# Layer-1 window attention: softmax normalisation moved onto the probabilities, and the value product computed feature-major

A Trainium2 kernel in Tile, reviewed for correctness before it was run.

## The reference

~~~python
import jax, jax.numpy as jnp
from jax import lax
import numpy as np
D_MODEL = 1024
BATCH = 1
SEQ = 1024
DEPTH = 2
DEC_BATCH = 1
DEC_SEQ = 32
PAST_LEN = 256
CHUNK = 64
N_A_LAYERS = DEPTH // 2
N_B_LAYERS = DEPTH - N_A_LAYERS
A_EXPAND = 128
A_HEADS = D_MODEL // A_EXPAND
A_DK = A_EXPAND
A_DV = D_MODEL // A_HEADS
B_HEAD_DIM = 64
B_Q_HEADS = D_MODEL // B_HEAD_DIM
B_KV_HEADS = 4
B_GROUP = B_Q_HEADS // B_KV_HEADS
WINDOW = 128
WIN_CHUNKS = WINDOW // CHUNK
D_FF = -(-8 * D_MODEL // (3 * 256)) * 256
ROPE_THETA = 10000.0
NORM_EPS = 1e-6
kernel_name = "hgrn2_yoco_swa_sink_stream_step"
F32 = jnp.float32
def rms_norm(x, w):
    xf = x.astype(F32)
    y = xf * lax.rsqrt(jnp.mean(xf * xf, axis=-1, keepdims=True) + NORM_EPS)
    return (y * w.astype(F32)).astype(x.dtype)
def rope(x, pos):
    half = x.shape[-1] // 2
    inv = ROPE_THETA ** (-jnp.arange(half, dtype=F32) / half)
    ang = pos.astype(F32)[:, None] * inv[None, :]
    cos = jnp.cos(ang)[:, None, :]
    sin = jnp.sin(ang)[:, None, :]
    xf = x.astype(F32)
    x1, x2 = xf[..., :half], xf[..., half:]
    return jnp.concatenate([x1 * cos - x2 * sin, x2 * cos + x1 * sin], axis=-1).astype(x.dtype)
def hgrn2_block(S, blk):
    q, k, v, lf = blk
    L = q.shape[1]
    b = jnp.cumsum(lf, axis=1)
    o_inter = jnp.einsum('blhk,bhkv->blhv', q * jnp.exp(b), S)
    causal = jnp.tril(jnp.ones((L, L), dtype=bool))
    e = b[:, :, None] - b[:, None, :]
    decay = jnp.exp(jnp.where(causal[None, :, :, None, None], e, -jnp.inf))
    scores = jnp.einsum('btshk,bshk->bhts', decay * q[:, :, None], k)
    o_intra = jnp.einsum('bhts,bshv->bthv', scores, v)
    b_last = b[:, -1]
    S_new = jnp.exp(b_last)[..., None] * S + jnp.einsum(
        'bshk,bshv->bhkv', k * jnp.exp(b_last[:, None] - b), v)
    return S_new, o_inter + o_intra
def hgrn2_scan(q, k, v, lf, S0, block_len):
    B, T = q.shape[:2]
    n = T // block_len
    def split(a):
        return a.reshape(B, n, block_len, *a.shape[2:]).swapaxes(0, 1)
    S, o = lax.scan(hgrn2_block, S0, (split(q), split(k), split(v), split(lf)))
    o = o.swapaxes(0, 1).reshape(B, T, A_HEADS, A_DV)
    return o, S
def hgrn2_mixer(h, w_in, lb, g_norm, w_out, S0, block_len):
    B, T, _ = h.shape
    q, f, i, g = jnp.split(h @ w_in, 4, axis=-1)
    lbf = lb.astype(F32)
    forget = lbf + (1.0 - lbf) * jax.nn.sigmoid(f.astype(F32))
    lf = jnp.log(forget)
    inp = 1.0 - forget
    shp = (B, T, A_HEADS, A_DK)
    o, S = hgrn2_scan(jax.nn.silu(q.astype(F32)).reshape(shp), inp.reshape(shp),
                      i.astype(F32).reshape(B, T, A_HEADS, A_DV), lf.reshape(shp),
                      S0.astype(F32), block_len)
    o = rms_norm(o, g_norm) * jax.nn.silu(g.astype(F32)).reshape(B, T, A_HEADS, A_DV)
    return o.reshape(B, T, D_MODEL).astype(h.dtype) @ w_out, S
def sink_attention(q, k, v, sinks, valid):
    s = jnp.einsum('bnqkgd,bnskd->bnkgqs', q.astype(F32), k.astype(F32)) * (B_HEAD_DIM ** -0.5)
    s = jnp.where(valid[None, :, None, None, None, :], s, -jnp.inf)
    sink = sinks.astype(F32).reshape(1, 1, B_KV_HEADS, B_GROUP, 1, 1)
    m = jnp.maximum(jnp.max(s, axis=-1, keepdims=True), sink)
    p = jnp.exp(s - m)
    denom = jnp.sum(p, axis=-1, keepdims=True) + jnp.exp(sink - m)
    return jnp.einsum('bnkgqs,bnskd->bnqkgd', p / denom, v.astype(F32))
def window_attention_prompt(q, k, v, sinks):
    B, T = q.shape[:2]
    n = T // CHUNK
    qb = q.reshape(B, n, CHUNK, B_KV_HEADS, B_GROUP, B_HEAD_DIM)
    def band(a):
        ap = jnp.pad(a, ((0, 0), (WIN_CHUNKS * CHUNK, 0), (0, 0), (0, 0)))
        ap = ap.reshape(B, n + WIN_CHUNKS, CHUNK, B_KV_HEADS, B_HEAD_DIM)
        return jnp.concatenate([ap[:, j:j + n] for j in range(WIN_CHUNKS + 1)], axis=2)
    key_pos = (jnp.arange(n)[:, None] - WIN_CHUNKS) * CHUNK + jnp.arange((WIN_CHUNKS + 1) * CHUNK)[None, :]
    o = sink_attention(qb, band(k), band(v), sinks, key_pos >= 0)
    return o.reshape(B, T, B_Q_HEADS * B_HEAD_DIM)
def window_attention_sample(q, k_all, v_all, sinks):
    B, T = q.shape[:2]
    Lk = k_all.shape[1]
    o = sink_attention(q.reshape(B, 1, T, B_KV_HEADS, B_GROUP, B_HEAD_DIM),
                       k_all[:, None], v_all[:, None], sinks, jnp.ones((1, Lk), dtype=bool))
    return o.reshape(B, T, B_Q_HEADS * B_HEAD_DIM)
def run_trunk(x, pos, hgrn_state, cache_k, cache_v, block_len,
              norm_mix_pre, norm_mix_post, norm_ffn_pre, norm_ffn_post, w_ffn_in, w_ffn_out,
              w_a_in, a_lower_bound, a_out_norm, w_a_out, kv_norm, w_kv, w_b_q, b_sinks, w_b_out):
    B, T, _ = x.shape
    lower = jnp.cumsum(jax.nn.softmax(a_lower_bound.astype(F32), axis=0), axis=0)
    new_states = []
    k_attn = v_attn = None
    for layer in range(DEPTH):
        h = rms_norm(x, norm_mix_pre[layer])
        if layer < N_A_LAYERS:
            mix, S = hgrn2_mixer(h, w_a_in[layer], lower[layer], a_out_norm[layer], w_a_out[layer],
                                 hgrn_state[layer], block_len)
            new_states.append(S.astype(x.dtype))
        else:
            if layer == N_A_LAYERS:
                k, v = jnp.split(rms_norm(x, kv_norm) @ w_kv, 2, axis=-1)
                k = rope(k.reshape(B, T, B_KV_HEADS, B_HEAD_DIM), pos)
                v = v.reshape(B, T, B_KV_HEADS, B_HEAD_DIM)
                if cache_k is None:
                    k_attn, v_attn = k, v
                else:
                    k_attn = jnp.concatenate([cache_k.astype(k.dtype), k], axis=1)
                    v_attn = jnp.concatenate([cache_v.astype(v.dtype), v], axis=1)
            j = layer - N_A_LAYERS
            q = rope((h @ w_b_q[j]).reshape(B, T, B_Q_HEADS, B_HEAD_DIM), pos)
            if cache_k is None:
                o = window_attention_prompt(q, k_attn, v_attn, b_sinks[j])
            else:
                o = window_attention_sample(q, k_attn, v_attn, b_sinks[j])
            mix = o.astype(x.dtype) @ w_b_out[j]
        x = x + rms_norm(mix, norm_mix_post[layer])
        hf = rms_norm(x, norm_ffn_pre[layer])
        a, b = jnp.split(hf @ w_ffn_in[layer], 2, axis=-1)
        x = x + rms_norm((jax.nn.silu(a) * b) @ w_ffn_out[layer], norm_ffn_post[layer])
    return x, jnp.stack(new_states), k_attn[:, -WINDOW:], v_attn[:, -WINDOW:]
def setup_inputs(seed: int = 0) -> dict:
    key = jax.random.key(seed)
    ks = jax.random.split(key, 24)
    nrm = jax.random.normal
    D = D_MODEL
    QW = B_Q_HEADS * B_HEAD_DIM
    KVW = B_KV_HEADS * B_HEAD_DIM
    return {
        "x_prompt": nrm(ks[0], (BATCH, SEQ, D), F32),
        "x_sample": nrm(ks[1], (DEC_BATCH, DEC_SEQ, D), F32),
        "state_hgrn": 0.5 * nrm(ks[2], (N_A_LAYERS, DEC_BATCH, A_HEADS, A_DK, A_DV), F32),
        "cache_k": nrm(ks[3], (DEC_BATCH, WINDOW, B_KV_HEADS, B_HEAD_DIM), F32),
        "cache_v": nrm(ks[4], (DEC_BATCH, WINDOW, B_KV_HEADS, B_HEAD_DIM), F32),
        "norm_mix_pre": 1.0 + 0.05 * nrm(ks[5], (DEPTH, D), F32),
        "norm_mix_post": 1.0 + 0.05 * nrm(ks[6], (DEPTH, D), F32),
        "norm_ffn_pre": 1.0 + 0.05 * nrm(ks[7], (DEPTH, D), F32),
        "norm_ffn_post": 1.0 + 0.05 * nrm(ks[8], (DEPTH, D), F32),
        "w_ffn_in": nrm(ks[9], (DEPTH, D, 2 * D_FF), F32) * D ** -0.5,
        "w_ffn_out": nrm(ks[10], (DEPTH, D_FF, D), F32) * D_FF ** -0.5,
        "w_a_in": nrm(ks[11], (N_A_LAYERS, D, 4 * D), F32) * D ** -0.5,
        "a_lower_bound": 0.1 * nrm(ks[12], (DEPTH, D), F32),
        "a_out_norm": 1.0 + 0.05 * nrm(ks[13], (N_A_LAYERS, A_HEADS, A_DV), F32),
        "w_a_out": nrm(ks[14], (N_A_LAYERS, D, D), F32) * D ** -0.5,
        "kv_norm": 1.0 + 0.05 * nrm(ks[15], (D,), F32),
        "w_kv": nrm(ks[16], (D, 2 * KVW), F32) * D ** -0.5,
        "w_b_q": nrm(ks[17], (N_B_LAYERS, D, QW), F32) * D ** -0.5,
        "b_sinks": 0.5 * nrm(ks[18], (N_B_LAYERS, B_Q_HEADS), F32),
        "w_b_out": nrm(ks[19], (N_B_LAYERS, QW, D), F32) * QW ** -0.5,
    }
def reference(x_prompt, x_sample, state_hgrn, cache_k, cache_v,
              norm_mix_pre, norm_mix_post, norm_ffn_pre, norm_ffn_post, w_ffn_in, w_ffn_out,
              w_a_in, a_lower_bound, a_out_norm, w_a_out, kv_norm, w_kv, w_b_q, b_sinks, w_b_out):
    weights = (norm_mix_pre, norm_mix_post, norm_ffn_pre, norm_ffn_post, w_ffn_in, w_ffn_out,
               w_a_in, a_lower_bound, a_out_norm, w_a_out, kv_norm, w_kv, w_b_q, b_sinks, w_b_out)
    Bp, Tp, _ = x_prompt.shape
    Ts = x_sample.shape[1]
    pos_prompt = jnp.arange(Tp)
    pos_sample = PAST_LEN + jnp.arange(Ts)
    zero_state = jnp.zeros((N_A_LAYERS, Bp, A_HEADS, A_DK, A_DV), x_prompt.dtype)
    y_prompt, st_p, k_p, v_p = run_trunk(x_prompt, pos_prompt, zero_state, None, None, CHUNK, *weights)
    y_sample, st_s, k_s, v_s = run_trunk(x_sample, pos_sample, state_hgrn, cache_k, cache_v, Ts, *weights)
    return (y_prompt, y_sample, st_p, st_s, k_p, v_p, k_s, v_s)
_drawn_inputs = setup_inputs
def setup_inputs(seed=0):
    import zlib
    import numpy as np
    out = dict(_drawn_inputs(seed))
    spreads = {}
    factors = {'b_sinks': 8.0}
    for name, (base, spread) in spreads.items():
        noise = np.random.default_rng([zlib.crc32(name.encode()), seed]).standard_normal(out[name].shape)
        drawn = base * np.exp(spread * noise) if base else spread * noise
        out[name] = __import__('jax').numpy.asarray(drawn.astype(out[name].dtype))
    for name, factor in factors.items():
        out[name] = (out[name] * factor).astype(out[name].dtype)
    return out
~~~

## The kernel before

This version passed the check below.

Parts that the change does not touch are left out, as marked.

~~~python
import numpy as np
from contextlib import ExitStack, nullcontext
import concourse.bass as bass
import concourse.bacc as bacc
import concourse.tile as tile
from concourse import bass_utils, mybir
F32 = mybir.dt.float32
F32R = mybir.dt.float32r
BF16 = mybir.dt.bfloat16
I32 = mybir.dt.int32
U8 = mybir.dt.uint8
AF = mybir.ActivationFunctionType
ALU = mybir.AluOpType
AX = mybir.AxisListType
PSUM = bass.MemoryType.PSUM
D = 1024
KT = 8
NP = 1024
NS = 32
NT = NP + NS
BL = [(0, 384), (384, 384), (768, 288)]
NB = 3
EPS = 1e-6
NF = 22
FBLK = [2, 4, 4, 4, 4, 4]
NEG = -1.0e38
PV = {n: 8 * i for i, n in enumerate(
# ... lines 28 to 47 left out
def build(nc, tc, I, O):
    ctx = ExitStack()
    mult, add, sub, mn = ALU.mult, ALU.add, ALU.subtract, ALU.min
    cp = ctx.enter_context(tc.tile_pool(name="cp", bufs=1))
    xp = ctx.enter_context(tc.tile_pool(name="xp", bufs=1))
    tp = ctx.enter_context(tc.tile_pool(name="tp", bufs=1))
    pm = ctx.enter_context(tc.tile_pool(name="pm", bufs=4, space=PSUM))
    wp = ctx.enter_context(tc.tile_pool(name="wp", bufs=1))
    def pool(name, side="left"):
        p = tc.tile_pool(name=name, bufs=1, reuse_waits="tile", side=side)
# ... lines 58 to 60 left out
    def tt(tag, bufs):
        return tp.tile([128, 384], F32, tag=tag, name=tag, bufs=bufs)
    def mmps():
        return pm.tile([128, 512], F32, tag="mm", name="mm")
    def tmp(bufs=4):
        return tp.tile([128, 384], F32, tag="tmp", name="tmp", bufs=bufs)
    def wunit(src, scale=None, pieces=1):
        st = wp.tile([128, 1024], F32, tag="wst", name="wst", bufs=2)
# ... lines 69 to 71 left out
        wh = wp.tile([128, 1024], F32R, tag="wh", name="wh", bufs=4)
        wl = wp.tile([128, 1024], F32R, tag="wl", name="wl", bufs=4)
# ... lines 74 to 87 left out
    ident = cp.tile([128, 128], F32, name="ident")
    pv = cp.tile([128, 96], F32, name="pv")
    nc.sync.dma_start(pv, I["pv"])
    ones = cp.tile([128, 128], F32, name="ones")
# ... lines 92 to 120 left out
    def newton(dst, ss, n, cnt, wtag):
        v = tp.tile([128, n], F32, tag=wtag + "v", name="nv", bufs=2)
        t = tp.tile([128, n], F32, tag=wtag + "t", name="nt", bufs=2)
# ... lines 124 to 156 left out
    def newx(b):
        W = BL[b][1]
        xh = xp.tile([128, KT, W], F32R, tag=f"xh{b}", name=f"xh{b}")
        xl = xp.tile([128, KT, W], F32R, tag=f"xl{b}", name=f"xl{b}")
        return xh, xl
    def put_x(b, k, src, xs, wname):
        W = BL[b][1]
# ... lines 164 to 170 left out
    def postnorm(b, mix, acc, w2, xold, wnext, spill, yout, done, more=None, fine=False):
        W = BL[b][1]
# ... lines 173 to 181 left out
        r2 = tp.tile([128, 3], F32, tag="r2", name="r2", bufs=2)
# ... lines 183 to 203 left out
        if yout is None:
            done(xs, None, None)
            yield
            r = cp.tile([128, 3], F32, tag=f"rt{b}", name=f"rt{b}")
            rstd(nacc, r)
            yield
            rb = cp.tile([128, W], F32, tag=f"rb{b}", name=f"rb{b}")
            rbcast(rb, r, W)
            done(xs, r, rb)
    def ffn(L, nx, post, wmix, w2, xold, wnext, spill, yout, res):
# ... lines 214 to 216 left out
        def fin_half(j, b, half):
            if j not in wu:
                wu[j] = wpair(I[f"wfi{L}"], j)
            if j not in gs:
                gs[j] = (gp.tile([128, NT], F32R, tag="gh", name="gh", bufs=5),
                         gp.tile([128, NT], F32R, tag="gl", name="gl", bufs=5))
            W = BL[b][1]
# ... lines 224 to 257 left out
        mix = mp.tile([128, KT, NT], F32, tag="mix", name="mix")
# ... lines 259 to 285 left out
        def step(b):
            if b not in ts:
# ... lines 288 to 290 left out
                ts[b] = postnorm(b, mix[:, :, c0:c0 + W], accs[b], w2, xold[b], wnext,
                                 None if spill is None else spill[b], None if yout is None else yout[b], done,
                                 lambda: mp.tile([128, 384], F32, tag="xo", name="xo", bufs=3))
# ... lines 294 to 329 left out
    V, KE = nc.vector, nc.gpsimd
    xs, rts, rbs = [None] * NB, [None] * NB, [None] * NB
    lb = cp.tile([128, 8], F32, name="lb")
    oml = cp.tile([128, 8], F32, name="oml")
    l0, l1 = pv[:, PV["lb0"]:PV["lb0"] + 8], pv[:, PV["lb1"]:PV["lb1"] + 8]
    mx = cp.tile([128, 8], F32, name="mx")
    e0 = cp.tile([128, 8], F32, name="e0")
    e1 = cp.tile([128, 8], F32, name="e1")
# ... lines 338 to 350 left out
    def outproj(b, arr, pre, w2, xold, wnext, spill, fine=False):
        W = BL[b][1]
        oh, ol = os[b]
        mix = mbs[b].tile([128, KT, 384], F32, tag="mixb", name="mixb", bufs=1)
        acc = newacc(b)
        for k in range(KT):
# ... lines 357 to 359 left out
            mm_fm(ps, W, units, (k % 2) * 128, lambda q: oh[:, q, :], lambda q: ol[:, q, :])
            nc.scalar.copy(mix[:, k, :W], ps[:, :W])
            sq_acc(acc, W, mix[:, k, :W], k == 0)
            yield
# ... lines 364 to 369 left out
    with tc.tile_pool(name="hp", bufs=1) as hp, \
            tc.tile_pool(name="hps", bufs=1, space=PSUM) as hps:
        def ht(tag, bufs=2):
            return hp.tile([128, 384], F32, tag=tag, name=tag, bufs=bufs)
        def xload(b, mid=None):
            W = BL[b][1]
            xs[b] = newx(b)
            acc = newacc(b)
            if b < 2:
                xa = mb.tile([128, KT, 384], F32, tag="mixb", name="mixb", bufs=1)
# ... lines 380 to 392 left out
            r = rts[b] = cp.tile([128, 3], F32, tag=f"rt{b}", name=f"rt{b}")
            rstd(acc, r, hps.tile([128, 512], F32, tag="po", name="po", bufs=1) if b == 0 else None)
            yield
            rb = rbs[b] = cp.tile([128, W], F32, tag=f"rb{b}", name=f"rb{b}")
            rbcast(rb, r, W, hps.tile([128, 512], F32, tag="hs", name="hs", bufs=1) if b == 0 else None)
        xl0 = xload(0, lambda: first_units.append(wunit(I["wfq"][1])))
        next(xl0)
        nc.sync.dma_start(ident, I["ident"])
        msk = hp.tile([128, 224], U8, name="msk")
        mf = tmp()
        nc.sync.dma_start(mf[:, :224], I["msk"])
        nc.vector.tensor_copy(msk, mf[:, :224])
        NAT = 2
        ats = [hp.tile([128, 3, 128], F32, name=f"at{i}") for i in range(NAT)]
        at32s = [hp.tile([128, 3, 32], F32, name=f"at32_{i}") for i in range(NAT)]
# ... lines 408 to 411 left out
        state = [hp.tile([128, 128], F32, name=f"state{h}") for h in range(8)]
        def vproj(p, b):
            units = wpair(I["wi"], p)
            W = BL[b][1]
            vt = vts[p, b] = hp.tile([128, 3, 256], F32, tag="vt", name="vt", bufs=2)
            for jl in range(3):
                rows = min(128, W - jl * 128)
                ps = mmps()
                mm_tm(ps, rows, units, xs[b][0], xs[b][1], jl * 128)
                yield
                nc.scalar.activation(vt[:rows, jl, :], ps[:rows, :256], AF.Copy, scale=rts[b][:rows, jl:jl + 1])
        v0 = vproj(0, 0)
        def gproj(p, b):
            units = wpair(I["wg"], p)
            W = BL[b][1]
            ro = hp.tile([128, 6], F32, tag="ro", name="ro", bufs=2)
            newton(ro, ssq[p, b], 6, 128, "n6")
            for jl in range(3):
                rows = min(128, W - jl * 128)
                ps = mmps()
                mm_tm(ps, rows, units, xs[b][0], xs[b][1], jl * 128)
                sg = hp.tile([128, 256], F32, tag="sg", name="sg", bufs=2)
# ... lines 434 to 440 left out
        def stage_a(c, h, b):
            W = BL[b][1]
# ... lines 443 to 448 left out
            c["XX"] = XX = hp.tile([128, 96, 10], F32, tag="XX", name="XX", bufs=2)
            if Wp > W:
                nc.gpsimd.memset(Ft[:, W:Wp], 1.0)
                nc.gpsimd.memset(XX[:, W // 4:Wp // 4, 0:4], 0.0)
            pf = mmps()
            mm_fm(pf, W, units, 0, lambda k: xh[:, k, :], lambda k: xl[:, k, :])
            yield
            pq_ = mmps()
            mm_fm(pq_, W, units, 128, lambda k: xh[:, k, :], lambda k: xl[:, k, :])
            if h == b == 0:
# ... lines 459 to 462 left out
            t = tmp()
            V.tensor_tensor(t[:, :W], pf[:, :W], rb[:, :W], mult)
            nc.scalar.activation(t[:, :W], t[:, :W], AF.Sigmoid)
            V.tensor_scalar(Ft[:, :W], t[:, :W], oml[:, h:h + 1], lb[:, h:h + 1], mult, add)
# ... lines 467 to 473 left out
        def stage_b(c):
# ... lines 475 to 477 left out
            c["YY"] = YY = hp.tile([128, 24, 28], F32, tag="YY", name="YY", bufs=1)
            c["ZZ"] = ZZ = hp.tile([128, 6, 112], F32, tag="ZZ", name="ZZ", bufs=1)
            c["K4"], c["K16"], c["K64"], c["Q64"] = K4, K16, K64, Q64 = ht("K4"), ht("K16", 1), ht("K64"), ht("Q64")
            SF = hp.tile([128, 96, 2], F32, tag="SF", name="SF", bufs=1)
            D4 = hp.tile([128, 96], F32, tag="D4", name="D4", bufs=1)
            D16 = hp.tile([128, 24], F32, tag="D16", name="D16", bufs=1)
            c["D64"] = D64 = hp.tile([128, 6], F32, tag="D64", name="D64", bufs=2)
# ... lines 485 to 488 left out
            X = XX[:, :W4]
# ... lines 490 to 492 left out
            Y = YY[:, :W16]
            Xv = X.rearrange("p (a b) x -> p a b x", b=4)
            Fw = Ft[:, :Wp].rearrange("p (a b i) -> p a b i", b=4, i=4)
            for i, ix in enumerate((0, 4, 7, 9)):
                V.tensor_tensor(Y[:, :, i:16:4], Xv[:, :, :, ix], Fw[:, :, :, 0], mult)
            suffix(Fv, W4)
            Kv = Kt[:, :Wp].rearrange("p (g i) -> p g i", i=4)
            K4v = K4[:, :Wp].rearrange("p (g i) -> p g i", i=4)
            nc.scalar.copy(K4v[:, :, 3], Kv[:, :, 3])
            KE.tensor_tensor(K4v[:, :, 2], Kv[:, :, 2], Fv[:, :, 3], mult)
            KE.tensor_tensor(D4[:, :W4], Fv[:, :, 0], SF[:, :W4, 0], mult)
            KE.tensor_tensor(K4v[:, :, 0:2], Kv[:, :, 0:2], SF[:, :W4], mult)
            def level(n, u, Dt, src, q_out, k_in, k_out, D_out):
                Dv = Dt.rearrange("p (g i) -> p g i", i=4)
                V.tensor_tensor(src[:, :, 4 * u:6 * u].rearrange("p a (b i) -> p a b i", i=u),
                                src[:, :, 2 * u:4 * u].rearrange("p a (b i) -> p a b i", i=u),
                                Dv[:, :, 1:3].unsqueeze(3).broadcast_to([128, n, 2, u]), mult)
                o, s = q_out(0, src[:, :, 0:u])
                nc.scalar.copy(o, s)
                for bb, off in ((1, u), (2, 4 * u)):
                    o, s = q_out(bb, src[:, :, off:off + u])
                    d = q_out(bb, Dv[:, :, 0:1].broadcast_to([128, n, u]))[1]
                    V.tensor_tensor(o, s, d, mult)
                V.tensor_tensor(src[:, :, 6 * u:7 * u], src[:, :, 5 * u:6 * u],
                                Dv[:, :, 1:2].broadcast_to([128, n, u]), mult)
                o, s = q_out(3, src[:, :, 6 * u:7 * u])
                V.tensor_tensor(o, s, q_out(3, Dv[:, :, 0:1].broadcast_to([128, n, u]))[1], mult)
                suffix(Dv, n)
                ki = k_in.rearrange("p (a b i) -> p a b i", b=4, i=u)
                ko = k_out.rearrange("p (a b i) -> p a b i", b=4, i=u)
                KE.tensor_tensor(D_out, Dv[:, :, 0], SF[:, :n, 0], mult)
                nc.scalar.copy(ko[:, :, 3], ki[:, :, 3])
                KE.tensor_tensor(ko[:, :, 2], ki[:, :, 2], Dv[:, :, 3:4].broadcast_to([128, n, u]), mult)
                KE.tensor_tensor(ko[:, :, 0:2], ki[:, :, 0:2],
                                 SF[:, :n].unsqueeze(3).broadcast_to([128, n, 2, u]), mult)
            Z = ZZ[:, :G]
            Zq = Z[:, :, 0:64].rearrange("p g (c b i) -> p g c b i", c=4, b=4)
# ... lines 530 to 535 left out
        def masked(at, at32, pa, pb, rows, q0, n):
            qs = slice(q0, q0 + n)
            def mask(off, g, x, x0, x1):
                m = msk[:rows, off:off + g * x].rearrange("p (g x) -> p g x", x=x)[:, :, x0:x1]
                return m.unsqueeze(1).broadcast_to([rows, n, g, x1 - x0])
            a = at32[:rows, qs].rearrange("p q (g i) -> p q g i", i=4)
            d = pa[:rows, qs, 0:80].rearrange("p q (g x) -> p q g x", x=10)
            for (o0, x0, x1) in ((0, 0, 4), (1, 4, 7), (2, 7, 9), (3, 9, 10)):
                V.copy_predicated(a[:, :, :, o0:4], mask(0, 8, 10, x0, x1), d[:, :, :, x0:x1])
            a = at32[:rows, qs].rearrange("p q (g i) -> p q g i", i=16)
            d = pa[:rows, qs, 80:128].rearrange("p q (g x) -> p q g x", x=24)
            for (o0, x0, x1) in ((4, 0, 12), (8, 12, 20), (12, 20, 24)):
                V.copy_predicated(a[:, :, :, o0:16], mask(80, 2, 24, x0, x1), d[:, :, :, x0:x1])
            for j in range(0, rows, 32):
                nc.scalar.copy(at[j:j + 32, qs, j:j + 32], at32[j:j + 32, qs])
            if rows == 32:
                V.copy_predicated(at[:32, q0, 16:32], msk[:32, 128:144], pb[:32, q0, 0:16])
                return
            for h0 in (0, 64):
                hs = slice(h0, h0 + 64)
                for (o0, x0, x1) in ((16, 0, 48), (32, 48, 80), (48, 80, 96)):
                    V.copy_predicated(at[hs, qs, h0 + o0:h0 + 64],
                                      msk[hs, 128 + x0:128 + x1].unsqueeze(1).broadcast_to([64, n, x1 - x0]),
                                      pb[hs, qs, x0:x1])
            nc.scalar.copy(at[0:64, qs, 64:128], pb[0:64, qs, 96:160])
        def stage_c(c):
            b = c["b"]
# ... lines 563 to 567 left out
            pa = hps.tile([128, 512], F32, tag="hsc", name="psA", bufs=2)[:, :384].rearrange("p (q x) -> p q x", q=3)
            pb = hps.tile([128, 512], F32, tag="hsc", name="psB", bufs=2)[:, :480].rearrange("p (q x) -> p q x", q=3)
            blocks = [(q, j) for q in range(n) for j in range(4)] + ([(2, 0)] if b == 2 else [])
            for (q, j) in blocks:
                rs = slice(32 * j, 32 * j + 32)
                cs = slice(q * 128 + 32 * j, q * 128 + 32 * j + 32)
                g = 32 * q + 8 * j
                nc.tensor.matmul(pa[rs, q, 0:80], Kt[:, cs], XX[:, g:g + 8, :].rearrange("p a b -> p (a b)"),
                                 start=True, stop=True, skip_group_check=True)
            for (q, j) in blocks:
                rs = slice(32 * j, 32 * j + 32)
                cs = slice(q * 128 + 32 * j, q * 128 + 32 * j + 32)
                g = 8 * q + 2 * j
                nc.tensor.matmul(pa[rs, q, 80:128].rearrange("p (a b) -> p a b", a=2), K4[:, cs], YY[:, g:g + 2, 4:28],
                                 start=True, stop=True, skip_group_check=True)
            if b == 2:
                nc.tensor.matmul(pb[:32, 2, 0:16], K16[:, 256:288], ZZ[:, 4, 16:32], start=True, stop=True,
                                 skip_group_check=True)
            for q in range(n):
                for h in range(2):
                    hs = slice(64 * h, 64 * h + 64)
                    nc.tensor.matmul(pb[hs, q, 0:96], K16[:, q * 128 + 64 * h:q * 128 + 64 * h + 64],
                                     ZZ[:, 2 * q + h, 16:112], start=True, stop=True, skip_group_check=True)
            for q in range(n):
                nc.tensor.matmul(pb[0:64, q, 96:160], K64[:, q * 128:q * 128 + 64],
                                 Q64[:, q * 128 + 64:q * 128 + 128], start=True, stop=True, skip_group_check=True)
            masked(at, at32, pa, pb, 128, 0, n)
            if b == 2:
                masked(at, at32, pa, pb, 32, 2, 1)
            c["D128"] = D128 = hp.tile([128, 3], F32, tag="D128", name="D128", bufs=2)
            Qh = Q64[:, :n * 128].rearrange("p (c t i) -> p c t i", t=2, i=64)
            Kh = K64[:, :n * 128].rearrange("p (c t i) -> p c t i", t=2, i=64)
            Dh = c["D64"][:, :2 * n].rearrange("p (c t) -> p c t", t=2)
            V.tensor_tensor(Qh[:, :, 1], Qh[:, :, 1], Dh[:, :, 0:1].broadcast_to([128, n, 64]), mult)
            KE.tensor_tensor(Kh[:, :, 0], Kh[:, :, 0], Dh[:, :, 1:2].broadcast_to([128, n, 64]), mult)
            KE.tensor_tensor(D128[:, :n], Dh[:, :, 0], Dh[:, :, 1], mult)
        def stage_d(c):
            h, b, n = c["h"], c["b"], c["n"]
            hc = (h % 2) * 128
            vt = vts[h // 2, b]
            Q64, K64 = c["Q64"], c["K64"]
            oraw = o_raw[h, b] = hp.tile([128, 3, 128], F32, tag="oraw", name="oraw", bufs=9)
            if h % 2 == 0:
                ssq[h // 2, b] = hp.tile([128, 6], F32, tag="ssq", name="ssq", bufs=2)
# ... lines 612 to 615 left out
            if b == 2:
                chunks.append((2, 32, c["AT"][:, 2, :], c["D64"][:, 4:5]))
                S0 = hp.tile([128, 128], F32, tag="S", name="S", bufs=1)
                nc.sync.dma_start(S0, I["state"][h])
            pt = hps.tile([128, 512], F32, tag="hs", name="pt", bufs=1)
            kT = hp.tile([128, 3, 128], F32, tag="kT", name="kT", bufs=1)
            po = hps.tile([128, 512], F32, tag="po", name="po", bufs=1)
            for (q, rows, _, _) in chunks:
                nc.tensor.transpose(pt[:rows, q * 128:q * 128 + 128], K64[:, q * 128:q * 128 + rows], ident)
            kTf = kT.rearrange("p a b -> p (a b)")
            nc.scalar.copy(kTf[:, :n * 128], pt[:, :n * 128])
            if b == 2:
                nc.scalar.copy(kTf[:32, 256:384], pt[:32, 256:384])
            for (q, rows, at, _) in chunks:
                nc.tensor.matmul(po[:rows, q * 128:q * 128 + 128], at[:rows, :rows], vt[:rows, q, hc:hc + 128],
                                 start=q == 0, stop=False, skip_group_check=True)
            yield
            pu = hps.tile([128, 512], F32, tag="hs", name="pu", bufs=1)
            for (q, rows, _, _) in chunks:
                nc.tensor.matmul(pu[:, q * 128:q * 128 + 128], kT[:rows, q], vt[:rows, q, hc:hc + 128],
                                 start=True, stop=True)
            for (q, rows, _, dcol) in chunks:
                j = 3 * b + q
                S = S0 if j == 8 else state[h]
                pq = pu[:, q * 128:q * 128 + 128]
                if j == 0:
                    nc.scalar.copy(S, pq)
                    continue
                nc.tensor.matmul(po[:rows, q * 128:q * 128 + 128], Q64[:, q * 128:q * 128 + rows], S, start=False,
                                 stop=True, skip_group_check=True)
                V.scalar_tensor_tensor(S, S, dcol, pq, mult, add)
                if j == 7:
# ... lines 648 to 652 left out
            of = oraw.rearrange("p a b -> p (a b)")
            nc.scalar.copy(of[:, :n * 128], po[:, :n * 128])
            if b == 2:
                nc.scalar.copy(of[:32, 256:384], po[:32, 256:384])
            for (q, rows, _, _) in chunks:
                jk = hp.tile([128, 128], F32, tag="jk", name="jk", bufs=1)
                nc.scalar.activation(jk[:rows], oraw[:rows, q, :], AF.Square, accum_out=sso[:rows, q:q + 1])
        def oback(b):
            W = BL[b][1]
            oh, ol = os[b] = newx(b)
            for h in range(8):
                pt = hps.tile([128, 512], F32, tag="hsc", name="pgt", bufs=2)
                for jl in range(3):
                    rows = min(128, W - jl * 128)
                    nc.tensor.transpose(pt[:, jl * 128:jl * 128 + rows], o_raw[h, b][:rows, jl, :],
                                        ident[:rows, :rows])
                nc.scalar.copy(oh[:, h, :], pt[:, :W])
                V.tensor_tensor(ol[:, h, :], pt[:, :W], oh[:, h, :].bitcast(F32), sub)
        def op0(b):
            return outproj(b, I["wao"], "a_out", "mix_post0", xin, "ffn_pre0", xs0d)
        OP = [op0(b) for b in range(NB)]
        p1 = p2 = None
        xld = None
        for b in range(NB):
            fill = {h: [] for h in range(8)}
            for p in range(4):
                fill[2 * p].append(lambda p=p, b=b: go(v0 if p == b == 0 else vproj(p, b), 4))
                if p < 3:
                    fill[2 * p + 3].append(lambda p=p, b=b: gproj(p, b))
            if b > 0:
                fill[1].append(lambda b=b: (gproj(3, b - 1), oback(b - 1)))
                o = OP[b - 1]
                for h in (2, 3, 4):
                    fill[h].append(lambda o=o: go(o, 2))
                if b == 1:
                    fill[6].append(lambda o=o: go(o, 2))
            if b == 2:
                for h, n in ((0, 1), (1, 2), (4, 1), (5, 1)):
# ... lines 691 to 738 left out
    def rope(b, units, res):
        W = BL[b][1]
        xh, xl = xs[b]
        pA = mmps()
        mm_fm(pA, W, units, 0, lambda k: xh[:, k, :], lambda k: xl[:, k, :])
        yield
        pB = mmps()
        mm_fm(pB, W, units, 128, lambda k: xh[:, k, :], lambda k: xl[:, k, :])
        if cosin[b] is None:
            yield
            c0 = BL[b][0]
            cosin[b] = [ap.tile([128, 384], F32, tag=t, name=t, bufs=1) for t in ("cosr", "sinr")]
            for t, n in zip(cosin[b], ("cos", "sin")):
                nc.sync.dma_start(t[:, :W], I[n][:, c0:c0 + W])
                nc.gpsimd.tensor_tensor(t[:, :W], t[:, :W], rbs[b][:, :W], mult)
        cosr, sinr = cosin[b]
        a = ap.tile([128, 2, 384], F32, tag="ra", name="ra", bufs=1)
# ... lines 756 to 759 left out
        nc.vector.tensor_tensor(a[:, 1, :W], pB[:, :W], cosr[:, :W], mult)
        nc.gpsimd.tensor_tensor(a[:, 0, :W], a[:, 0, :W], t1[:, :W], sub)
        nc.gpsimd.tensor_tensor(a[:, 1, :W], a[:, 1, :W], t2[:, :W], add)
        res.append(a)
    def kproj(b):
        c0, W = BL[b]
# ... lines 766 to 771 left out
        kb = kbs[b] = ap.tile([128, 4, 512], F32, tag="kb", name="kb", bufs=2)
        for du in range(2):
            rs = slice(du * 64, du * 64 + 64)
            if b > 0:
                nc.sync.dma_start(kb[rs, :, 0:128], kds[b - 1].rearrange("g hf r t -> (hf r) g t")[:, :, 256:384])
            nc.sync.dma_start(kb[rs, :, 128:128 + W], kd.rearrange("g hf r t -> (hf r) g t"))
        if b == 2:
            nc.sync.dma_start(O["kp"], a[:, :, 128:256])
            nc.sync.dma_start(O["ks"][:, :, 96:128], a[:, :, 256:288])
    def vproj1(b):
        W = BL[b][1]
        xh, xl = xs[b]
        units = wpair(I["wv"], 0, scale="kv")
        for jl in range(3):
            rows = min(128, W - jl * 128)
            ps = mmps()
            mm_tm(ps, rows, units, xh, xl, jl * 128)
            yield
            j = 3 * b + jl
            vf = vts[j] = ap.tile([128, 256], F32, tag="vt", name="vt", bufs=6)
# ... lines 792 to 805 left out
    go(gv)
    ap2c, ap2 = pool("ap2")
    mbc, mb = pool("mb1", "right")
    mbs[:] = [mb, mb, None]
    os = [None] * NB
    nx = [None] * NB
    with tc.tile_pool(name="aps", bufs=1, space=PSUM, reuse_waits="tile") as aps:
        nsink = ap2.tile([128, 16], F32, name="nsink")
# ... lines 814 to 817 left out
        mk = ap2.tile([128, 384], BF16, name="mk")
        nc.vector.tensor_copy(mk, mkf)
        kc = ap2.tile([128, 4, 128], F32, name="kc")
        nc.sync.dma_start(kc, I["ckd"])
        vc = ap2.tile([128, 256], F32, name="vc")
# ... lines 823 to 826 left out
        def qproj(b, g):
            W = BL[b][1]
# ... lines 829 to 832 left out
            for hf in range(2):
                nc.sync.dma_start(qd[:, :, hf].rearrange("pi pr r t -> (pi pr) r t"), a[:, hf, :W])
            qt = ap2.tile([128, 2, W], F32, tag="qt", name="qt", bufs=4)
            nc.sync.dma_start(qt, qd.rearrange("pi pr hf r t -> (pr hf r) pi t"))
            qts[b, g] = qt
        def att_s(b, g, jl):
            j = 3 * b + jl
            samp = j == 8
            rows = 32 if samp else 128
            qs = slice(jl * 128, jl * 128 + rows)
            kb = kbs[b]
            if samp:
                keys = [(kc, 0, 128), (kb, 384, 32)]
                vals = [(vc, 128), (vts[8], 32)]
                lo, kend = 0, 160
            elif j == 0:
                keys, vals, lo, kend = [(kb, 128, 128)], [(vts[0], 128)], 128, 256
            else:
                keys, vals, lo, kend = [(kb, jl * 128, 256)], [(vts[j - 1], 128), (vts[j], 128)], 0, 256
            rm = ap2.tile([128, 4], F32, tag="rm", name="rm", bufs=2)
            pss = [aps.tile([128, 512], F32, tag="sc", name="sc", bufs=2).rearrange("p (h k) -> p h k", h=2)
                   for _ in range(2)]
            for pi in range(2):
                off = lo
                for (kt_, k0, n) in keys:
                    for pr in range(2):
                        rsl = slice(pr * 64, pr * 64 + 64)
                        nc.tensor.matmul(pss[pr][:rows, pi, off:off + n], qts[b, g][rsl, pi, qs],
                                         kt_[rsl, g, k0:k0 + n], start=pi == 0 and off == lo, stop=samp,
                                         skip_group_check=True)
                    off += n
            if not samp:
                for (c0, k0) in ((0, 128), (192, 256)):
                    if c0 < lo:
                        continue
                    for pr in range(2):
                        rsl = slice(pr * 64, pr * 64 + 64)
                        nc.tensor.matmul(pss[pr][:, :, c0:c0 + 64], mk[rsl, 0:128], mk[rsl, k0:k0 + 128], start=False,
                                         stop=True, skip_group_check=True)
            for pr in range(2):
                nc.vector.tensor_reduce(rm[:rows, pr:4:2], pss[pr][:rows, :, lo:kend], AX.X, ALU.max)
            ng = ap2.tile([128, 4], F32, tag="ng", name="ng", bufs=2)
            es = ap2.tile([128, 4], F32, tag="es", name="es", bufs=2)
            rs = ap2.tile([128, 4], F32, tag="rs", name="rs", bufs=3)
            nsg = nsink[:rows, 4 * g:4 * g + 4]
            nc.vector.scalar_tensor_tensor(ng[:rows], rm[:rows], -0.125, nsg, mult, mn)
            nc.vector.tensor_tensor(es[:rows], ng[:rows], nsg, sub)
            P = ap2.tile([128, 4, 256], F32, tag="P", name="P", bufs=3)
            for hh in (0, 2, 1, 3):
                nc.scalar.activation(P[:rows, hh, lo:kend], pss[hh % 2][:rows, hh // 2, lo:kend], AF.Exp,
                                     bias=ng[:rows, hh:hh + 1], scale=0.125, accum_out=rs[:rows, hh:hh + 1])
            nc.scalar.activation(es[:rows], es[:rows], AF.Exp)
            nc.vector.tensor_tensor(rs[:rows], rs[:rows], es[:rows], add)
            nc.vector.reciprocal(rs[:rows], rs[:rows])
            return dict(b=b, g=g, rows=rows, qs=qs, vals=vals, lo=lo, P=P, rs=rs)
        def att_t(c):
            rows, P = c["rows"], c["P"]
            N = 4 * rows
            off = c["lo"]
            c["pt"] = []
            for i, (vt, n) in enumerate(c["vals"]):
                ptp = aps.tile([128, 512], F32, tag="pt", name="ptp", bufs=2)
                for hh in range(4):
                    nc.tensor.transpose(ptp[:n, hh * rows:hh * rows + rows], P[:rows, hh, off:off + n],
                                        ident[:rows, :rows])
                off += n
                pts = ap2.tile([128, 512], F32, tag="pts", name="pts", bufs=4)
                if i == 0:
                    nc.scalar.copy(pts[:n, :N], ptp[:n, :N])
                else:
                    nc.vector.tensor_copy(pts[:n, :N], ptp[:n, :N])
                c["pt"].append(pts)
        def att_v(c):
            rows, g, vals = c["rows"], c["g"], c["vals"]
            po = mmps()
            for hh in range(4):
                for i, ((vt, n), pts) in enumerate(zip(vals, c["pt"])):
                    nc.tensor.matmul(po[:rows, hh * 64:hh * 64 + 64], pts[:n, hh * rows:hh * rows + rows],
                                     vt[:n, g * 64:g * 64 + 64], start=i == 0, stop=i == len(vals) - 1)
            ot = c["ot"] = ap2.tile([128, 256], F32, tag="ot", name="ot", bufs=2)
            nc.vector.tensor_tensor(ot[:rows].rearrange("p (h d) -> p h d", h=4),
                                    po[:rows, 0:256].rearrange("p (h d) -> p h d", h=4),
                                    c["rs"][:rows].unsqueeze(2).broadcast_to([rows, 4, 64]), mult)
        def att_o(c):
            rows, g, qs, ot = c["rows"], c["g"], c["qs"], c["ot"]
            oh, ol = os[c["b"]]
            pf = mmps()
            for a in range(2):
                nc.tensor.transpose(pf[:, a * rows:a * rows + rows], ot[:rows, a * 128:a * 128 + 128],
                                    ident[:rows, :rows])
            pw = pf[:, 0:2 * rows].rearrange("p (a q) -> p a q", a=2)
            nc.scalar.copy(oh[:, 2 * g:2 * g + 2, qs], pw)
            nc.vector.tensor_tensor(ol[:, 2 * g:2 * g + 2, qs], pw, oh[:, 2 * g:2 * g + 2, qs].bitcast(F32), sub)
        def op1(b):
            return outproj(b, I["wbo"], None, "mix_post1", xs1d, "ffn_pre1", xs2d, b == 0)
        go(gv, 4)
        gq = [qproj(0, g) for g in range(4)]
        for g in range(4):
            go(gq[g])
            if g in (1, 2):
                go(f0)
            go(gq[g])
        K, Vp, Q = {}, {}, {}
        for b in (1, 2):
            take(b)
            K[b], Vp[b] = kproj(b), vproj1(b)
            Q[b] = [qproj(b, g) for g in range(4)]
        OP = [op1(b) for b in range(NB)]
        plan = {0: {}, 1: {}, 2: {}}
        k, v, q = K[1], Vp[1], Q[1]
        plan[0] = {0: [(k, 1)], 1: [(k, 2)], 2: [(v, 2)], 3: [(v, 2)], 4: [(v, 2)], 5: [(q[0], 1)], 6: [(q[0], 1)],
                   7: [(q[1], 1)], 8: [(q[1], 1)], 9: [(q[2], 1)], 10: [(q[2], 1)], 11: [(q[3], 1)], 12: [(q[3], 1)]}
        k, v, q, o = K[2], Vp[2], Q[2], OP[0]
        plan[1] = {0: [(k, 3)], 1: [(o, 1)], 2: [(v, 4)], 3: [(v, 2), (q[0], 1)], 4: [(q[0], 1)], 5: [(o, 1)],
                   6: [(q[1], 1)], 7: [(q[1], 1)], 8: [(o, 1)], 9: [(q[2], 1)], 10: [(q[2], 1)], 11: [(o, 1)],
                   12: [(o, 1)]}
        p, o = OP[0], OP[1]
        plan[2] = {0: [(p, 1)], 1: [(p, 1)], 2: [(p, 1)], 3: [(p, 1), (q[3], 1)], 4: [(p, 2), (q[3], 1)],
                   5: [(p, 3), (o, 1)], 6: [(o, 1)], 7: [(o, 1), (p, 1)], 8: [(o, 1)], 9: [(o, 1), (p, 1)],
                   10: [(o, 1)], 11: [(o, 1)], 12: [(o, 1)]}
        last_o = []
        for b in range(NB):
            os[b] = newx(b)
            prev = None
            for u in range(13):
                c = att_s(b, u // 3, u % 3) if u < 12 else None
                for f, n in plan[b][u]:
                    go(f, n)
                if last_o:
                    att_o(last_o.pop())
                if prev is not None:
                    att_t(prev)
                    att_v(prev)
                    last_o.append(prev)
                prev = c
            att_o(last_o.pop())
        close(ap2c)
    mb2c, mbs[2] = pool("mb1b", "right")
    post = OP[2]
    for i in range(8):
        go(post)
        if i in (1, 2, 6, 7):
            go(OP[1], 2 if i == 2 else 1)
    close(apc)
    run(ffn(1, nx, post, (mb2c, mbc), "ffn_post1", xs2d, None, None, [O[f"y{b}"] for b in range(NB)], [None] * NB))
    ctx.close()
def _units(w, groups):
    k, _ = w.shape
    out = []
    for cols in groups:
        sub = w[:, cols].reshape(k // 512, 4, 128, 256)
        out.append(sub.transpose(0, 2, 1, 3).reshape(k // 512, 128, 1024))
    return np.ascontiguousarray(np.concatenate(out, 0))
def _fout_units(w):
    out = []
    k = 0
    for f in FBLK:
        width = 1024 // f
        blk = w[k * 128:(k + f) * 128].reshape(f, 128, f, width)
        out.append(blk.transpose(2, 1, 0, 3).reshape(f, 128, 1024))
        k += f
    return np.ascontiguousarray(np.concatenate(out, 0))
def pack(inp):
    g = {k: np.asarray(v) for k, v in inp.items()}
    x = np.concatenate([g["x_prompt"][0], g["x_sample"][0]], 0)
    xt = x.T.reshape(KT, 128, NT).transpose(1, 0, 2)
    A = {f"x{b}": np.ascontiguousarray(xt[:, :, c0:c0 + W]) for b, (c0, W) in enumerate(BL)}
# ... lines 1000 to 1020 left out
    A["pv"] = np.ascontiguousarray(np.concatenate([v.reshape(8, 128).T for v in vecs], 1))
    A["sinks"] = np.ascontiguousarray(np.broadcast_to(g["b_sinks"][0][None, :], (128, 16)))
    A["state"] = np.ascontiguousarray(g["state_hgrn"][0, 0])
    ck = g["cache_k"][0].reshape(128, 4, 2, 32)
# ... lines 1025 to 1027 left out
    A["cv"] = np.ascontiguousarray(g["cache_v"][0].reshape(128, 256))
    A["ident"] = np.eye(128, dtype=np.float32)
    A["msk"] = _masks()
    mk = np.zeros((128, 384), np.float32)
# ... lines 1032 to 1041 left out
    A["cos"] = np.ascontiguousarray(np.tile(np.cos(ang).astype(np.float32), (4, 1)))
    A["sin"] = np.ascontiguousarray(np.tile(np.sin(ang).astype(np.float32), (4, 1)))
    return A
OUTS = {**{f"y{b}": (128, KT, W) for b, (_, W) in enumerate(BL)},
        "st_p": (8, 128, 128), "st_s": (8, 128, 128), "kp": (128, 2, 128), "ks": (128, 2, 128),
        "vp": (128, 256), "vs": (128, 256)}
def unpack(R):
    y = np.concatenate([R[f"y{b}"] for b in range(NB)], 2).transpose(1, 0, 2).reshape(D, NT).T
    def kk(a):
        return np.ascontiguousarray(a.reshape(4, 32, 2, 128).transpose(3, 0, 2, 1).reshape(1, 128, 4, 64))
    return (np.ascontiguousarray(y[:NP])[None], np.ascontiguousarray(y[NP:])[None],
            R["st_p"][None, None], R["st_s"][None, None],
            kk(R["kp"]), R["vp"].reshape(1, 128, 4, 64), kk(R["ks"]), R["vs"].reshape(1, 128, 4, 64))
def kernel(**inputs):
    A = pack(inputs)
    nc = bacc.Bacc("TRN2", target_bir_lowering=False, num_devices=1)
    I = {k: nc.dram_tensor("in_" + k, v.shape, mybir.dt.from_np(v.dtype), kind="ExternalInput").ap()
         for k, v in A.items()}
    O = {k: nc.dram_tensor("out_" + k, s, F32, kind="ExternalOutput").ap() for k, s in OUTS.items()}
    with tile.TileContext(nc) as tc:
        build(nc, tc, I, O)
    r = bass_utils.run_bass_kernel_spmd(nc, [{"in_" + k: v for k, v in A.items()}], core_ids=[0])
    return unpack({k: r.results[0]["out_" + k] for k in OUTS})
~~~

## The change

The change scales the exponentials `P` by the reciprocal denominator `rs` inside `att_s`. `att_v` can then use the values as the stationary operand and write the attention output with features on partitions. This removes the `ot` tile, the two output transposes and the whole `att_o` stage. It also saves one PSUM tile per unit and shortens the software pipeline by one step.

~~~diff
--- before.py
+++ after.py
@@ -872,9 +872,9 @@
             for pr in range(2):
                 nc.vector.tensor_reduce(rm[:rows, pr:4:2], pss[pr][:rows, :, lo:kend], AX.X, ALU.max)
             ng = ap2.tile([128, 4], F32, tag="ng", name="ng", bufs=2)
             es = ap2.tile([128, 4], F32, tag="es", name="es", bufs=2)
-            rs = ap2.tile([128, 4], F32, tag="rs", name="rs", bufs=3)
+            rs = ap2.tile([128, 4], F32, tag="rs", name="rs", bufs=2)
             nsg = nsink[:rows, 4 * g:4 * g + 4]
             nc.vector.scalar_tensor_tensor(ng[:rows], rm[:rows], -0.125, nsg, mult, mn)
             nc.vector.tensor_tensor(es[:rows], ng[:rows], nsg, sub)
             P = ap2.tile([128, 4, 256], F32, tag="P", name="P", bufs=3)
@@ -883,9 +883,11 @@
                                      bias=ng[:rows, hh:hh + 1], scale=0.125, accum_out=rs[:rows, hh:hh + 1])
             nc.scalar.activation(es[:rows], es[:rows], AF.Exp)
             nc.vector.tensor_tensor(rs[:rows], rs[:rows], es[:rows], add)
             nc.vector.reciprocal(rs[:rows], rs[:rows])
-            return dict(b=b, g=g, rows=rows, qs=qs, vals=vals, lo=lo, P=P, rs=rs)
+            nc.vector.tensor_tensor(P[:rows, :, lo:kend], P[:rows, :, lo:kend],
+                                    rs[:rows].unsqueeze(2).broadcast_to([rows, 4, kend - lo]), mult)
+            return dict(b=b, g=g, rows=rows, qs=qs, vals=vals, lo=lo, P=P)
         def att_t(c):
             rows, P = c["rows"], c["P"]
             N = 4 * rows
             off = c["lo"]
@@ -902,28 +904,18 @@
                 else:
                     nc.vector.tensor_copy(pts[:n, :N], ptp[:n, :N])
                 c["pt"].append(pts)
         def att_v(c):
-            rows, g, vals = c["rows"], c["g"], c["vals"]
-            po = mmps()
-            for hh in range(4):
-                for i, ((vt, n), pts) in enumerate(zip(vals, c["pt"])):
-                    nc.tensor.matmul(po[:rows, hh * 64:hh * 64 + 64], pts[:n, hh * rows:hh * rows + rows],
-                                     vt[:n, g * 64:g * 64 + 64], start=i == 0, stop=i == len(vals) - 1)
-            ot = c["ot"] = ap2.tile([128, 256], F32, tag="ot", name="ot", bufs=2)
-            nc.vector.tensor_tensor(ot[:rows].rearrange("p (h d) -> p h d", h=4),
-                                    po[:rows, 0:256].rearrange("p (h d) -> p h d", h=4),
-                                    c["rs"][:rows].unsqueeze(2).broadcast_to([rows, 4, 64]), mult)
-        def att_o(c):
-            rows, g, qs, ot = c["rows"], c["g"], c["qs"], c["ot"]
+            rows, g, qs, vals = c["rows"], c["g"], c["qs"], c["vals"]
             oh, ol = os[c["b"]]
-            pf = mmps()
-            for a in range(2):
-                nc.tensor.transpose(pf[:, a * rows:a * rows + rows], ot[:rows, a * 128:a * 128 + 128],
-                                    ident[:rows, :rows])
-            pw = pf[:, 0:2 * rows].rearrange("p (a q) -> p a q", a=2)
-            nc.scalar.copy(oh[:, 2 * g:2 * g + 2, qs], pw)
-            nc.vector.tensor_tensor(ol[:, 2 * g:2 * g + 2, qs], pw, oh[:, 2 * g:2 * g + 2, qs].bitcast(F32), sub)
+            pav = mmps()[:, :2 * rows].rearrange("p (a q) -> p a q", a=2)
+            for i, ((vt, n), pts) in enumerate(zip(vals, c["pt"])):
+                ph = pts[:n, :4 * rows].rearrange("p (pi pr q) -> p pi pr q", pi=2, pr=2)
+                for pr in range(2):
+                    nc.tensor.matmul(pav[pr * 64:pr * 64 + 64], vt[:n, g * 64:g * 64 + 64], ph[:, :, pr, :],
+                                     start=i == 0, stop=i == len(vals) - 1, skip_group_check=True)
+            nc.scalar.copy(oh[:, 2 * g:2 * g + 2, qs], pav)
+            nc.vector.tensor_tensor(ol[:, 2 * g:2 * g + 2, qs], pav, oh[:, 2 * g:2 * g + 2, qs].bitcast(F32), sub)
         def op1(b):
             return outproj(b, I["wbo"], None, "mix_post1", xs1d, "ffn_pre1", xs2d, b == 0)
         go(gv, 4)
         gq = [qproj(0, g) for g in range(4)]
@@ -949,24 +941,19 @@
         p, o = OP[0], OP[1]
         plan[2] = {0: [(p, 1)], 1: [(p, 1)], 2: [(p, 1)], 3: [(p, 1), (q[3], 1)], 4: [(p, 2), (q[3], 1)],
                    5: [(p, 3), (o, 1)], 6: [(o, 1)], 7: [(o, 1), (p, 1)], 8: [(o, 1)], 9: [(o, 1), (p, 1)],
                    10: [(o, 1)], 11: [(o, 1)], 12: [(o, 1)]}
-        last_o = []
         for b in range(NB):
             os[b] = newx(b)
             prev = None
             for u in range(13):
                 c = att_s(b, u // 3, u % 3) if u < 12 else None
                 for f, n in plan[b][u]:
                     go(f, n)
-                if last_o:
-                    att_o(last_o.pop())
                 if prev is not None:
                     att_t(prev)
                     att_v(prev)
-                    last_o.append(prev)
                 prev = c
-            att_o(last_o.pop())
         close(ap2c)
     mb2c, mbs[2] = pool("mb1b", "right")
     post = OP[2]
     for i in range(8):
~~~

## The check

The check is the build for the chip, then a run in the instruction-level simulator with its race detector on. The run must end, and the outputs must be finite and agree with the reference within bounds. The ways it can end:

A. it passes
B. a data race: two accesses to the same memory (SBUF, PSUM or DRAM) that nothing orders, a PSUM bank conflict among them
C. a semaphore race: a wait that different increments can meet, or an increment or clear that is not ordered with a wait and can change what the wait sees
D. deadlock or hang: instructions wait on each other for ever, whether the build finds the cycle, the simulator stops, or the run times out
E. NaN or inf turns up in an output or on the way
F. wrong values: finite, but they differ from the reference by more than the check allows
G. a read of memory that was never written or still holds another tile's data, or an access out of bounds
H. the build refuses the kernel: no space, an operand or instruction that the hardware rules do not allow, or a check of the builder such as low-precision accumulation
I. the chip stops the program with an error

## The review, before the run

**Layout.** The old path put head `2a + p//64`, feature `p % 64`, at `oh[p, 2g+a, q]`. The new `ph` splits columns as `(pi pr q)`, so head = 2·pi + pr. It writes `pav[pr*64 + d, pi, q]`, which is the same place. The sample unit (rows 32, second key set n = 32) also fits. Safe.

**PSUM accumulation.** The `pr=0` and `pr=1` groups are open together in one bank. They cover partitions 0–63 and 64–127. The Trainium skill's PSUM page says a starting matmul clears written-bits only in the quadrants it writes, so neither start wipes the other group. The moving operand has at most 256 columns. Safe.

**Normalisation.** `rs[:rows].unsqueeze(2)` broadcasts per head over `lo:kend`, exactly the range the exponentials wrote. The multiply is in place, with equal indices on input and output. The denominator includes the sink, so it is positive. The fp32 difference is only rounding. Safe.

**`rs` with two buffers.** Its last reader is now inside `att_s`, so two are enough. `P` (3) and `pts` (4) keep their lifetimes: `att_t` and `att_v` still run one trip later.

**`os[b]` against `xs[b]`.** This is the doubtful place. `newx(b)` takes tags `xh{b}`/`xl{b}` from `xp`, which has `bufs=1`. The first write of `os[b]` therefore waits until every reader of the old `xs[b]` has been scheduled.
- b = 0: all four `gq` projections finish before the loop. Safe.
- b = 1: `plan[0]` finishes `K[1]`, `Vp[1]` and `Q[1]` by u = 12. Safe.
- b = 2: `plan[2]` has `3: [(p, 1), (q[3], 1)], 4: [(p, 2), (q[3], 1)]`. `qproj(2, 3)` still reads `xs[2]` for `pA` at u = 3 and `pB` at u = 4. Every copy into `os[2]` is held until the `pB` matmuls are placed.

**Counting `mm` slots for b = 2.** `pm` has `bufs=4`, and tiles of one tag are first written in code order.

Before the change:
- `att_o(0)` at u = 2 and `att_o(1)` at u = 3 held two blocked `pf` tiles.
- Each `po` drained freely into `ot`.
- With `pA` that makes three held slots, which leaves one for the OP[0] work and `pB`.

After the change:
- u = 1: `pav` of unit 0 is held, because `nc.scalar.copy(oh[:, 2 * g:2 * g + 2, qs], pav)` cannot run.
- u = 2: `pav` of unit 1 is held.
- u = 3: `pA` is taken, then `pav` of unit 2 is held.
- All four slots are now full, and three of them wait for `pB`.
- u = 4: `(p, 2)` comes first, then `pB`. Both need the slot of `pA`.

So everything depends on `pA` draining before `pB` gets a bank. The rope arithmetic is traced after `pB`. Its temporaries `t1` and `t2` are created in omitted lines, probably with `tmp()`. If `t1` (from `pB`) is written before `t2` (from `pA`) under one tag, `pA` cannot be released.

Even with the other order, OP[0] gets in the way. Its step count puts the post-norm at u = 3–5: 8 column steps end at u = 2, the first reduction falls at u = 3, and the broadcast with the first row updates falls at u = 4. The broadcast presumably takes an `mm` tile, and the updates use `tmp` tiles that depend on it. Those `tmp` writes precede `t2` in code order. The circle is then: broadcast needs `pA`'s bank, `pA` needs `t2`, `t2` needs earlier `tmp` tiles, and those need the broadcast.

Reordering other ready work does not help, since all of these are data dependencies, same-tag order and slot waits. The build would find no schedulable instruction.

The remaining doubt is the omitted code. If `pA` is read only into tiles that wait on neither `pB` nor OP[0], one slot suffices and the kernel passes.

**Races and capacity.** Dependencies are tracked per tile and no manual semaphore is touched. SBUF use falls. A bank conflict is unlikely.

Least trusted: the three held `pav` tiles against `q[3]` in `plan[2]`.

A 19%, B 1%, C 1%, D 72%, E 1%, F 2%, G 1%, H 2%, I 1%

Forecast: D

## The result

The version deadlocked.

~~~text
DeadlockException: Deadlock detected!
Tile xo_19447 (needed by I-19448, InstDMACopy from kernel.py::178) is waiting for a slot of tag 'xo' (without tag= or offset=, a tile's tag is its name) of pool 'tp' (bufs=2); all of that tag's slots are held by xo_19316, xo_19318.
Tile xh2_19065 (needed by I-19210, InstTensorCopy from kernel.py::916) is waiting for a slot of tag 'xh2' (without tag= or offset=, a tile's tag is its name) of pool 'xp' (bufs=1); all of that tag's slots are held by xh2_16224.
Tile wst_19953 (needed by I-19954, InstDMACopy from kernel.py::71) is waiting for a slot of tag 'wst' (without tag= or offset=, a tile's tag is its name) of pool 'wp' (bufs=2); all of that tag's slots are held by wst_19768, wst_19774.
Tile wh_19770 (needed by I-19772, InstTensorCopy from kernel.py::82) is waiting for a slot of tag 'wh' (without tag= or offset=, a tile's tag is its name) of pool 'wp' (bufs=4); all of that tag's slots are held by wh_19341, wh_19353, wh_19606, wh_19612.
Tile mm_19439 (needed by I-19440, InstMatmult from kernel.py::155) is waiting for a slot of tag 'mm' (without tag= or offset=, a tile's tag is its name) of pool 'pm' (bufs=4); all of that tag's slots are held by mm_19205, mm_19282, mm_19363, mm_19402.
Tile pts_19725 (needed by I-19726, InstTensorCopy from kernel.py::903) is waiting for a slot of tag 'pts' (without tag= or offset=, a tile's tag is its name) of pool 'ap2' (bufs=4); all of that tag's slots are held by pts_19506, pts_19513, pts_19648, pts_19655.
Tile ptp_19828 (needed by I-19829, InstMatmult from kernel.py::898) is waiting for a slot of tag 'pt' of pool 'aps' (bufs=2); all of that tag's slots are held by ptp_19720, ptp_19727.
If the tiles on a line above must be live at the same time, raise bufs= for their tag or give some of them another tag.
  line 1048, in kernel: with tile.TileContext(nc) as tc:
~~~

## The repair

A later version passed the same check. Against the failing version:

~~~diff
--- before.py
+++ after.py
@@ -901,19 +901,19 @@
                 pts = ap2.tile([128, 512], F32, tag="pts", name="pts", bufs=4)
                 if i == 0:
                     nc.scalar.copy(pts[:n, :N], ptp[:n, :N])
                 else:
                     nc.vector.tensor_copy(pts[:n, :N], ptp[:n, :N])
                 c["pt"].append(pts)
         def att_v(c):
             rows, g, qs, vals = c["rows"], c["g"], c["qs"], c["vals"]
             oh, ol = os[c["b"]]
-            pav = mmps()[:, :2 * rows].rearrange("p (a q) -> p a q", a=2)
+            pav = aps.tile([128, 512], F32, tag="pt", name="pav", bufs=2)[:, :2 * rows].rearrange("p (a q) -> p a q", a=2)
             for i, ((vt, n), pts) in enumerate(zip(vals, c["pt"])):
                 ph = pts[:n, :4 * rows].rearrange("p (pi pr q) -> p pi pr q", pi=2, pr=2)
                 for pr in range(2):
                     nc.tensor.matmul(pav[pr * 64:pr * 64 + 64], vt[:n, g * 64:g * 64 + 64], ph[:, :, pr, :],
                                      start=i == 0, stop=i == len(vals) - 1, skip_group_check=True)
             nc.scalar.copy(oh[:, 2 * g:2 * g + 2, qs], pav)
             nc.vector.tensor_tensor(ol[:, 2 * g:2 * g + 2, qs], pav, oh[:, 2 * g:2 * g + 2, qs].bitcast(F32), sub)
         def op1(b):
             return outproj(b, I["wbo"], None, "mix_post1", xs1d, "ffn_pre1", xs2d, b == 0)
~~~

## Why

**The cause.** `pav = mmps()[:, :2 * rows]...` in `att_v` takes a slot of tag `mm` (`bufs=4`). Its only exit is `nc.scalar.copy(oh[:, 2 * g:2 * g + 2, qs], pav)` and the subtract after it. Those write `os[b]`, which shares the one slot of `xh{b}`/`xl{b}` with `xs[b]`. For b = 2, `plan[2]` leaves a reader of `xs[2]` for u = 4: the `pB` matmuls of `q[3]`.

**Code order, with the printed numbers.** A tile and an instruction each take one number.
- `mm_19205` is `pav` of unit 0 (u = 1). Four matmuls follow, and then the copy is I-19210, the instruction the tool names at line 916.
- `mm_19282` is `pav` of unit 1 (u = 2). Its four matmuls and two evacuations end at 19288. `att_s` at u = 3 takes 27 numbers, ending at 19315. The next number is `xo_19316`, the first tile of the `(p, 1)` step at u = 3.
- `mm_19363` is `pA` of `q[3]` (u = 3). If `mm_fm` is 24 matmuls (its body is left out), these and the 14 numbers of `att_t` lead exactly to 19402.
- `mm_19402` is `pav` of unit 2. Its evacuation ends at 19408 and `att_s` at u = 4 ends at 19435.
- `mm_19439` therefore lies in the `(p, 2)` step at u = 4, inside OP[0]'s post-norm. `xo_19447`, from `postnorm`, follows it.
- `pB` is traced after that, in the `(q[3], 1)` step.

**The circle.**
- The three `pav` tiles wait for `xh2_19065`, whose slot `xh2_16224` (`xs[2]`) holds.
- That slot waits for the `pB` matmuls.
- `pB` needs an `mm` slot, and `mm_19439` comes before it under that tag.
- All four slots are held by `mm_19205, mm_19282, mm_19363, mm_19402`: three `pav` and `pA`.

Before the change, `po` emptied into `ot`. The stuck tiles were `pf` of units 0 and 1, from `att_o` at u = 2 and u = 3. With `pA` that made three, so one slot stayed free. Dropping `att_o` brought the tile that depends on `os[b]` one trip earlier, and the third one took the last slot.

**Downstream waiters.** `xo` fits updates waiting on the post-norm. `wh` and `wst` fit units waiting for their matmuls, among them `q[3]`'s pair, which `pB` still needs. `pts` and `ptp` fit later units whose `pav` cannot start.

**The repair.** One line moves `pav` to `aps`, tag `"pt"`. A stuck `pav` now holds a `pt` slot. At most two can be stuck, and then later transposes wait, but `pB` and OP[0] need no `pt` slot. `pA`, the post-norm tile and `pB` fit in `mm`, `xs[2]` is released, and the `pav` tiles drain. This cures the circle: the edge from a stuck `pav` to the `mm` tag is gone. Raising `bufs` of `mm` was not open, because `pm` 4 + `sc` 2 + `pt` 2 already fill the eight banks.

The scaling of `P`, `rs` with `bufs=2`, the new matmul layout and the removal of `att_o` stay unchanged in the version that passed, so none of them fails this check by itself.

**Not settled.** Why `pA` could not drain is not shown. Its readers come after the `pB` matmuls, and all of them lie in left-out lines. The order of `t1` and `t2` under one tag, or earlier `tmp` tiles of OP[0], could each explain it. That line 155 is the broadcast is likely, not shown. Moving `q[3]` to an earlier trip might also break the circle (not run).

## On a chip

The fault never reaches a chip: the build stops with `DeadlockException`, so there is no program to run. The circle is nonetheless real for these slots and this code order rather than an over-strict check, since the `pav` tiles wait for work that needs the banks they hold. This rests on the tool message and the code.

## The review in hindsight

The forecast of D was right, and so was the place. The step that decided it was to ask, for each b, which reader of `xs[b]` is still untraced when `os[b]` is first written. The review found `pB` of `q[3]` at u = 4, then counted `mm` slots trip by trip: `pav` 0, `pav` 1, `pA`, `pav` 2. The tool's four holders match that list. Counting the old version the same way (two `pf` plus `pA`) explained why it had passed with one slot spare.

The explanation of why `pA` stays held was marked as conditional, and it remains so. The proposed circle through `tmp` tiles does not appear in the message, which names `xo` as the post-norm's other waiter. The review needed only that `pA` is still held, and the message shows that.

## What to carry to other kernels

When a change lets a PSUM tile empty straight into a long-lived buffer instead of into scratch, ask when that buffer's slot comes free, and count how many such PSUM tiles can pile up before then. Compare the pile with the tag's `bufs`, including tiles of other stages that share the tag and the work that must run to free the buffer. Removing a pipeline stage can move that demand one trip earlier and use up the last spare slot. Giving the stuck tile an existing tag of the same tile size that the freeing work does not use removes that edge of the circle without more banks; the waiters on that tag then need the same count.
